# A change to a kernel

A Trainium2 kernel in raw Bass. Each change is traced through the code before it is run; then its result is given, and at the end why.

## The inputs

From the reference program:

~~~python
D_MODEL = 1024
BATCH = 1
SEQ = 256
DEPTH = 1
D_RNN = 1024
RNN_BLOCKS = 8
RNN_BLOCK_W = D_RNN // RNN_BLOCKS
CONV_W = 4
LRU_C = 8.0
N_HEADS = 8
HEAD_DIM = 128
D_ATTN = N_HEADS * HEAD_DIM
ROT_DIM = HEAD_DIM // 4
ROPE_THETA = 500000.0
DILATED_GROUPS = ((128, 1), (512, 4), (2048, 16))
NEG_INF = -1e30
IN_WIDTHS = (D_RNN, D_RNN, D_ATTN, D_ATTN, D_ATTN, D_ATTN, D_MODEL, D_MODEL)
D_IN = sum(IN_WIDTHS)
IN_SPLITS = [int(s) for s in np.cumsum(IN_WIDTHS)[:-1]]
NORM_EPS = 1e-6
DEPTH_2 = 2
PLE_DIM = 256
D_FF = 2816
EPS = 1e-6
ROPE_THETA_2 = 10000.0
RET_THETA = 10000.0
N_NORMS = 7
A_HEADS = 4
A_DK = 128
A_DV = 128
A_CHUNK = 64
B_Q_HEADS = 8
B_KV_HEADS = 2
B_HEAD_DIM = 64
B_WINDOW = 128
B_BLOCK = 128
C_HEADS = 4
C_DK = 256
C_DV = 512
C_CHUNK = 128
N_EVEN = (DEPTH_2 + 1) // 2
N_ODD = DEPTH_2 // 2
A_KW = A_HEADS * A_DK
A_VW = A_HEADS * A_DV
B_QW = B_Q_HEADS * B_HEAD_DIM
B_KW = B_KV_HEADS * B_HEAD_DIM
EVEN_IN = 2 * A_KW + 2 * A_VW + B_QW + 2 * B_KW
def setup_inputs(seed=0):
    out = dict(first_inputs(seed))
    for name, value in second_inputs(seed + 1).items():
        if name != "x":
            out[name + "_2"] = value
    return out
def setup_inputs(seed=0):
    import zlib
    import numpy as np
    out = dict(_drawn_inputs(seed))
    spreads = {}
    factors = {'g_norm': 8.0,
     'b_mod': 4.484,
     'b_gate': 27.388,
     'conv_b': 7.419,
     'b_a': 63.762,
     'b_x': 50.495,
     'hgrn_lb_2': 6.031}
    for name, (base, spread) in spreads.items():
        noise = np.random.default_rng([zlib.crc32(name.encode()), seed]).standard_normal(out[name].shape)
        drawn = base * np.exp(spread * noise) if base else spread * noise
        out[name] = __import__('jax').numpy.asarray(drawn.astype(out[name].dtype))
    for name, factor in factors.items():
        out[name] = (out[name] * factor).astype(out[name].dtype)
    return out
~~~

## The kernel

This version passes the check below. Parts that the changes do not touch are left out, as marked.

~~~python
import math
from contextlib import ExitStack
import numpy as np
import concourse.bass as bass
from concourse import mybir
from concourse.alu_op_type import AluOpType as ALU
F32 = mybir.dt.float32
F32R = mybir.dt.float32r
I32 = mybir.dt.int32
ACT = mybir.ActivationFunctionType
AX_X = mybir.AxisListType.X
P = 128
SEQ, D = 256, 1024
TOK = SEQ // P
KC = D // P
UNIT = 2048
RING = 4
BANK = 512
EPS = 1e-6
NEG = -1e30
HEADS, HD = 8, 128
ROT1 = HD // 4
CONV_W = 4
LRU_C = 8.0
FF = 2816
FF_TILES = FF // 256
FF_FIRST, FF_LAST = 2, FF_TILES - 1
FF_LOOPS = (FF_LAST - FF_FIRST) // 2 - 1
FF_CHUNKS = FF // P
PLE = 256
A_HEADS, A_CHUNK = 4, 64
B_HEADS, B_HD, B_KV = 8, 64, 2
C_HEADS, C_DK, C_DV = 4, 256, 512
FREQ1, FREQB, FREQC = ROT1 // 2, B_HD // 2, C_DK // 2
FREQS = FREQ1 + FREQB + FREQC
ROPE1 = slice(0, FREQ1)
ROPEB = slice(FREQ1, FREQ1 + FREQB)
ROPEC = slice(FREQ1 + FREQB, FREQS)
N_MOD1, N_MOD2 = 8, 4
U_IN, U_OUT = 32, 12
U_GATE = 20
U_FFN_IN, U_FFN_OUT = 2 * FF_TILES, FF_CHUNKS // 2
U_EVEN_OUT, U_EVEN, U_ODD_IN, U_ODD_OUT = 4, 17, 24, 8
U_TOTAL = U_IN + U_OUT + 4 * (U_FFN_IN + U_FFN_OUT) + U_EVEN + U_ODD_IN + U_ODD_OUT + 2 * 4
R_TOTAL = U_TOTAL + N_MOD1 + N_MOD2
def raw_of(u):
    return u + N_MOD1 + (N_MOD2 if u >= U_GATE else 0)
def loads_of(u):
    return raw_of(u) - N_MOD1
G_XZ0, G_Q, G_K, G_V, G_ZA, G_XZ1, G_GR, G_GA, G_OA, G_OR, G_WO = range(11)
SLOTS = 8 * 11
HEAD_SLOT = 38
CONV = ((11, 12, 13), (51, 52, 53))
GATE_R, GATE_I, DECAY, GATED = (17, 57), (20, 59), (20, 60), (21, 61)
RECURRENCE, KEPT, MULT, SCAN = (25, 61), (25, 65), (27, 67), (28, 67)
# ... lines 56 to 63 stand in the diff
SWA_MIXES = (15, 17, 20, 22)
ODD_Q, ODD_K, ODD_G0, ODD_G1, ODD_V0, ODD_V1, ODD_O0, ODD_O1 = range(8)
RET_TURNS, RET_MIXES = (43, 48, 52, 57), (38, 43, 48, 52)
RET_SQUARES, RET_OUT = (39, 44, 48, 53), (41, 46, 50, 55)
ODD_TURNS = {7: 0, 12: 1, 15: 0, 20: 1}
ODD_HEADS = {23: (0, 1), 25: (2, 3)}
COL, _at = {}, 0
for _name, _n in (("c", 8), ("g_norm", 8), ("b_mod", 16), ("conv_w", 32), ("conv_b", 8), ("b_a", 8),
                  ("b_x", 8), ("lam", 8), ("lb", 8)):
    COL[_name] = _at
    _at += _n
N_COLS = _at
SETUP = N_COLS + 8 + FREQS + P
def build(nc, io):
    with ExitStack() as ctx:
        def sem(name):
            return ctx.enter_context(nc.semaphore(name))
        base = [(nc.sbuf_usable_end - nc.sbuf_bytes_remaining + 31) // 32 * 32]
        def placed(name, shape, dtype, at):
            return nc.alloc_sbuf_tensor_at(name, shape, dtype, offset=at)
        def sb(name, shape, dtype=F32):
            at = base[0]
            base[0] += (4 * int(np.prod(shape[1:])) + 31) // 32 * 32
            assert base[0] <= nc.sbuf_usable_end, (name, base[0], nc.sbuf_usable_end)
            return placed(name, shape, dtype, at)
        raw = sb("raw", [P, RING, UNIT])
        whi = sb("whi", [P, RING, UNIT], F32R)
        wlo = sb("wlo", [P, RING, UNIT], F32R)
        mod_raw = placed("mod_raw", [P, N_MOD1, UNIT], F32, base[0] - 8 * RING * UNIT)
        h = sb("h", [P, TOK, D])
        xn = sb("xn", [P, TOK, D])
        feeds = sb("feeds", [P, 2, KC, SEQ], F32R)
        feed_hi, feed_lo = feeds[:, 0, :, :], feeds[:, 1, :, :]
        g_at = base[0]
        gpre = sb("gpre", [P, D])
        gpost = sb("gpost", [P, D])
        bgate = placed("bgate", [P, 2 * D], F32, g_at)
        sin_t = sb("sin_t", [P, TOK, FREQS])
        cos_t = sb("cos_t", [P, TOK, FREQS])
        c_act = sb("c_act", [P, KC])
        mod = sb("mod", [P, 16])
        scale_g = sb("scale_g", [P, KC])
        sp8 = sb("sp8", [P, KC])
        nsp8 = sb("nsp8", [P, KC])
        lb = sb("lb", [P, A_HEADS])
        om_lb = sb("om_lb", [P, A_HEADS])
        lb_m1 = sb("lb_m1", [P, A_HEADS])
        pos_f = sb("pos_f", [P, 4])
        mhalf = sb("mhalf", [P, A_HEADS])
# ... lines 113 to 128 left out
        tiny = sb("tiny", [P, 10, KC])
# ... lines 130 to 161 left out
        sz = sb("sz", [P, KC, SEQ])
        full = placed("full", [P, KC, SEQ], F32, sz_at)
# ... lines 164 to 181 left out
        ones = sb("ones", [P, P])
# ... lines 183 to 226 left out
        qcT = sb("qcT", [P, KC, SEQ])
        kcT = sb("kcT", [P, KC, SEQ])
        feed2_hi = placed("feed2_hi", [P, KC, SEQ], F32R, pool_at)
        feed2_lo = placed("feed2_lo", [P, KC, SEQ], F32R, pool_at + 4 * KC * SEQ)
# ... lines 231 to 235 left out
        acc = [ctx.enter_context(nc.psum_tensor(f"acc{t}", [P, 2 * BANK], F32)) for t in range(TOK)]
# ... lines 237 to 241 left out
        loaded = [sem(f"loaded{i}") for i in range(RING)]
# ... lines 243 to 246 left out
        hi_ready = sem("hi_ready")
# ... lines 248 to 251 left out
        mod_columns = sem("mod_columns")
        shift_part, scale_part = sem("shift_part"), sem("scale_part")
        columns_read = sem("columns_read")
# ... lines 255 to 285 left out
        gate_zeroed, gate_bias = sem("gate_zeroed"), sem("gate_bias")
        gateb_ready, gateb_moved = sem("gateb_ready"), sem("gateb_moved")
        silu_done = sem("silu_done")
        v_ready = sem("v_ready")
        ret_mixed, ret_taken = sem("ret_mixed"), sem("ret_taken")
        aux_ready, aux_read = sem("aux_ready"), sem("aux_read")
        f_sig, logs_ready, b_ready = sem("f_sig"), sem("logs_ready"), sem("b_ready")
        ea_ready, ebd_in, keys_ready = sem("ea_ready"), sem("ebd_in"), sem("keys_ready")
        sink_in, sink_exp = sem("sink_in"), sem("sink_exp")
        even_consts, swa_scored, swa_max, swa_p = sem("even_consts"), sem("swa_scored"), sem("swa_max"), sem("swa_p")
        swa_mixed, pt_ready, q_silu, hgrn_out = sem("swa_mixed"), sem("pt_ready"), sem("q_silu"), sem("hgrn_out")
        sq_ready, sqm_ready, rstdm_ready, silu_ready, gated = (
            sem("sq_ready"), sem("sqm_ready"), sem("rstdm_ready"), sem("silu_ready"), sem("gated"))
        gate_scaled, hid_made, hid_split = sem("gate_scaled"), sem("hid_made"), sem("hid_split")
        rest_copied = sem("rest_copied")
        ple_gate, ple_mul, ple_hi, ple_lo = sem("ple_gate"), sem("ple_mul"), sem("ple_hi"), sem("ple_lo")
        ple_done, ple_out = sem("ple_done"), sem("ple_out")
        def lanes(t):
            return slice(P * t, P * t + P)
        def wait_rest(engine, u, it=None):
            engine.wait_ge(lo_ready, u + 1 if it is None else it * RING + (u + 1))
        def mod_source(half, r):
            pair, part = r // 2, slice(D * (r % 2), D * (r % 2) + D)
            if half == 0:
                return mod_raw[:, pair, part]
            return mod_raw[:, RING + 2 + pair, part] if pair < 2 else mod_more[:, pair - 2, part]
        def by_kind(ap, half):
            return ap.rearrange("p (s f) -> p s f", s=2)[:, :, 4 * half:4 * half + 4]
        def mod_count(half, r):
            return half * len(MOD_DVE[0]) + MOD_DVE[half].index(r) + 1
        MODS_USED = len(MOD_DVE[0]) + len(MOD_DVE[1])
        def wait_gate_used(engine, r):
            engine.wait_ge(mod_used, MODS_USED + r + 1)
        def by_two(ap):
            return ap.rearrange("p (i n) -> p i n", i=2)
        def chunks(ap, n=4):
            return [ap[:, P * i:P * i + P] for i in range(n)]
        gates_at = []
        block = ctx.enter_context(nc.Block())
        @block.scalar
        def _(act):
            n = {"u": 0, "e": [0, 0], "first": 0, "used": 0, "tb": 0, "ss": 0, "h": 0, "ple": 0, "mix": 0, "pre": 0,
                 "scaled": 0, "made": 0}
            def hi(times=1, it=None):
                for _ in range(times):
                    u = n["u"]
                    n["u"] += 1
                    if u >= U_TOTAL:
                        return
# ... lines 335 to 341 stand in the diff
                    act.activation(whi[:, u % RING, :], raw[:, u % RING, :], ACT.Copy).then_inc(hi_ready, 1)
            def sums(t, units=RING, it=None):
                n["e"][t] += 1
                if t == 0:
                    n["first"] += 1
                    act.wait_ge(first_sums, n["first"] if it is None else it + n["first"])
                else:
                    n["used"] += units
                    act.wait_ge(unit_used, n["used"] if it is None else it * RING + n["used"])
            def mix():
                n["mix"] += 1
                act.wait_ge(mix_ready, n["mix"])
            def square_sum(src, junk):
                i = n["ss"] % 4
                n["ss"] += 1
                act.activation(junk, src, ACT.Square, accum_out=ss[:, i:i + 1]).then_inc(ss_ready, 1)
            def pre_square(t, junk):
                act.activation(junk, h[:, t, :], ACT.Square, accum_out=pre_ss[:, t:t + 1]).then_inc(pre_sums, 1)
            def pre_scale(t):
                n["pre"] += 1
                act.wait_ge(pre_rstd, n["pre"])
            def next_turn(it=None):
                b, k = n["tb"] % 2, n["tb"] // 2
                n["tb"] += 1
                act.wait_ge(turned[b], (0 if it is None else it) + (k + 1))
                return b
            def feed(dst, t, parts=2):
                for i in range(parts):
                    b = next_turn()
                    act.activation(dst[:, 4 * i:4 * i + 4, lanes(t)],
                                   turn[:, b, :].rearrange("p (c s) -> p c s", c=4), ACT.Copy).then_inc(fed_hi, 1)
            def after_h():
                n["h"] += 1
                act.wait_ge(h_ready, n["h"])
            def load_gains(dst, src, signal):
                act.dma_start(dst[:, :], src.partition_broadcast(P)).then_inc(signal, 16)
            def first_rows():
                act.wait_ge(rstd_ready, 1)
                act.activation(xn[:, 0, :], h[:, 0, :], ACT.Copy, scale=rs[:, 0:1]).then_inc(x_staged[0], 1)
            def first_feed(half, t):
                b = next_turn()
                act.wait_ge(mod_done, half + 1)
                for c in range(4):
                    f = 4 * half + c
                    act.activation(full[:, f, lanes(t)], turn[:, b, P * c:P * c + P], ACT.Identity,
                                   bias=mod[:, f:f + 1], scale=scale_g[:, f:f + 1])\
                        .then_inc(moved[b] if c == 3 else first_full, 1)
                act.wait_ge(first_full, 3 * (2 * half + t + 1))
                act.wait_ge(moved[b], half + 1)
                part = (slice(None), slice(4 * half, 4 * half + 4), lanes(t))
                act.activation(feed_hi[part], full[part], ACT.Copy).then_inc(fed_hi, 1)
            act.wait_ge(setup_loaded, 16)
            act.activation(c_act[:, :], cols[:, COL["c"]:COL["c"] + KC], ACT.Silu).then_inc(c_ready, 1)
            act.wait_ge(x_loaded[0], 16)
            square_sum(h[:, 0, :], xn[:, 0, :])
# ... lines 397 to 405 stand in the diff
            first_feed(1, 1)
            def block1_sums(g, t):
                if g in (G_Q, G_K):
                    sums(t)
                    act.activation(xn[:, t, :], acc[t][:, :], ACT.Copy).then_inc(acc_free[t], 1)
                elif g == G_V:
                    sums(t)
                    act.activation(v1[:, t, :], acc[t][:, :], ACT.Copy).then_inc(acc_free[t], 1)
                elif g in (G_XZ0, G_XZ1):
                    sums(t)
                    act.activation(xn[:, t, 0:BANK], acc[t][:, 0:BANK], ACT.Copy).then_inc(staged_act, 1)
                    act.activation(xn[:, t, BANK:D], acc[t][:, BANK:D], ACT.Silu).then_inc(acc_free[t], 1)
                elif g == G_ZA:
                    sums(t)
                    act.activation(yat[:, t, :], acc[t][:, :], ACT.Silu).then_inc(acc_free[t], 1)
                elif g in (G_GR, G_GA):
                    sums(t)
                    act.wait_ge(acc_free[t], n["e"][t])
                    dst = sgr if g == G_GR else sga
                    act.activation(dst[:, t, :], dst[:, t, :], ACT.Sigmoid).then_inc(gates_ready, 1)
                elif g == G_OA:
                    sums(t)
                    act.wait_ge(rnn_out, 2)
                    act.activation(feed_hi[:, :, lanes(t)], sz[:, :, lanes(t)], ACT.Copy).then_inc(rnn_fed_hi, 1)
                elif g == G_OR:
                    sums(t)
                elif g == G_WO:
                    sums(t)
                    after_h()
                    square_sum(h[:, t, :], xn[:, t, :])
            def block1_turned(g, t):
                if g in (G_Q, G_K):
                    n["tb"] += 1
                    b = next_turn()
                    dst = qT if g == G_Q else kT
                    act.activation(dst[:, 4:8, lanes(t)], turn[:, b, :].rearrange("p (c s) -> p c s", c=4),
                                   ACT.Copy).then_inc(moved[b], 1)
                elif g in (G_XZ0, G_XZ1):
                    b = next_turn()
                    if g == G_XZ1 and t == 0:
                        act.wait_ge(rnn_out, 1)
                    act.activation(xr[:, :, CONV_W - 1 + P * t:CONV_W - 1 + P * t + P],
                                   turn[:, b, :].rearrange("p (c s) -> p c s", c=4), ACT.Copy).then_inc(moved[b], 1)
                    n["tb"] += 1
                    if t == TOK - 1:
                        half = 0 if g == G_XZ0 else 1
                        act.wait_ge(moved[b], n["tb"] // 2)
                        act.wait_ge(pads_ready, 1)
                        for c in range(4):
# ... lines 455 to 498 left out
            for s in range(SLOTS + 1):
                g, j = s // 8, s % 8
                if s == SLOTS:
                    hi()
                if s == HEAD_SLOT + 2 * (HEADS - 1):
                    head_exp(HEADS - 1)
                if s == 8 * (G_GA + 1):
                    hi()
# ... lines 507 to 517 left out
                if j in (5, 6, 7) or (j == 0 and 0 < s < SLOTS and g != G_GA + 1):
                    hi()
# ... lines 520 to 554 left out
            def ffn(second, layer):
# ... lines 556 to 577 left out
                def tile_hi(j, it=None):
                    n["made"] += 1
                    act.wait_ge(hid_made, n["made"] if it is None else it * 2 + n["made"])
                    at = slice(2 * j, 2 * j + 2) if it is None else bass.ds(it * 4 + 2 * j, 2)
                    act.activation(hid_hi[:, at, :], hid[:, :, 0, :], ACT.Copy).then_inc(fed_hi, 1)
                def tile_done(j, it=None):
                    hi(1, it)
                    tile_rest(1, it)
                    hi(1, it)
# ... lines 587 to 618 left out
                hi(3)
                n["tb"] += 1
                hidden(0)
                hi()
# ... lines 623 to 638 left out
                hi(3)
                if not second and layer == 0:
                    embed(0)
                hi()
                hi(3)
                for t in range(TOK):
                    sums(t, units=U_FFN_OUT)
                    square_sum(acc[t][:, :], xn[:, t, :])
                    if t == 0:
                        hi()
# ... lines 649 to 652 left out
                    if t == 0:
                        hi(3)
            def embedding(layer):
# ... lines 656 to 673 left out
                hi(2)
                if not layer:
# ... lines 676 to 679 left out
                    hi()
                    square_half(0)
                else:
                    hi()
# ... lines 684 to 693 left out
                hi()
            def mixer_end(units, junk):
                for t in range(TOK):
                    sums(t, units)
                    square_sum(acc[t][:, :], xn[:, t, :])
                    if t == 0:
                        hi()
# ... lines 701 to 703 left out
                    if t == 0:
                        hi(3)
            def even():
# ... lines 707 to 771 left out
                hi(2)
                embed(1)
                hi()
                evacuate_swa(1)
                hi()
                probs(0)
                forget_query(0)
                hi()
                probs_turned(0)
                probs(1)
                hi()
                hi()
# ... lines 784 to 786 left out
                hi()
# ... lines 788 to 798 left out
                hi()
# ... lines 800 to 807 left out
                hi(2)
# ... lines 809 to 813 left out
                hi()
# ... lines 815 to 823 left out
                hi()
                fed("h0", 0, 0)
                hi()
# ... lines 827 to 829 left out
                hi()
                feed(feed_hi, 0)
                hi()
# ... lines 833 to 836 left out
                hi()
                after_h()
                pre_square(1, ymix[:, 1, :])
            def odd():
# ... lines 841 to 866 left out
                for s in range(8 * ODD_O1 + 2):
# ... lines 868 to 875 left out
                    if s == 53:
                        hi()
# ... lines 878 to 881 left out
                    if s != 53 and g < ODD_O1 and j in (5, 6, 7) or j == 0 and g:
                        hi()
# ... lines 884 to 899 left out
        def _(sp):
# ... lines 901 to 907 left out
            sp.dma_start(raw[:, 0, :], io["units"][N_MOD1]).then_inc(loaded[0], 16)
            sp.dma_start(mod_raw[:, RING + 2, :], io["units"][4]).then_inc(mod_loaded[4], 16)
            sp.dma_start(raw[:, 1, :], io["units"][N_MOD1 + 1]).then_inc(loaded[1], 16)
# ... lines 911 to 913 left out
            for j in (2, 3):
                sp.dma_start(raw[:, j, :], io["units"][N_MOD1 + j]).then_inc(loaded[j], 16)
# ... lines 916 to 919 left out
            with sp.Fori(0, U_GATE // RING - 1) as it:
                for j in range(RING):
                    wait_rest(sp, j, it)
                    sp.dma_start(raw[:, j, :], io["units"][bass.ds(it * RING + (N_MOD1 + RING + j), 1)][0])\
                        .then_inc(loaded[j], 16)
            for j in range(N_MOD2):
                wait_rest(sp, U_GATE - RING + j)
                sp.dma_start(raw[:, j, :], io["units"][N_MOD1 + U_GATE + j]).then_inc(loaded[j], 16)
            for j in range(RING):
                wait_gate_used(sp, j)
                sp.dma_start(raw[:, j, :], io["units"][raw_of(U_GATE) + j]).then_inc(loaded[j], 16)
            with sp.Fori(0, U_TOTAL // RING - U_GATE // RING - 1) as it:
                for j in range(RING):
                    wait_rest(sp, U_GATE + j, it)
                    sp.dma_start(raw[:, j, :], io["units"][bass.ds(it * RING + (raw_of(U_GATE) + RING + j), 1)][0])\
                        .then_inc(loaded[j], 16)
            for u in range(U_TOTAL // RING * RING, U_TOTAL):
                wait_rest(sp, u - RING)
                sp.dma_start(raw[:, u % RING, :], io["units"][raw_of(u)]).then_inc(loaded[u % RING], 16)
# ... lines 939 to 946 left out
        def _(pool):
# ... lines 948 to 952 left out
            def rstd(times=1):
                for _ in range(times):
# ... lines 955 to 988 left out
            pool.memset(ones[:, :], 1.0)
# ... lines 990 to 1023 left out
        def _(dve):
# ... lines 1025 to 1032 left out
            def lo(times=1, it=None):
                for _ in range(times):
# ... lines 1035 to 1038 left out
                    dve.wait_ge(hi_ready, u + 1 if it is None else it * RING + (u + 1))
                    dve.tensor_tensor(wlo[:, u % RING, :], raw[:, u % RING, :],
                                      whi[:, u % RING, :].bitcast(F32), ALU.subtract).then_inc(lo_ready, 1)
# ... lines 1042 to 1093 left out
                    ins = dve.scalar_tensor_tensor(h[:, t, halves[half]], out[:, halves[half]], r, h[:, t, halves[half]],
                                                   ALU.mult, ALU.add)
                    if not next_norm:
                        ins.then_inc(normed, 1)
                    else:
                        if half == 0:
                            mark(ins)
                            settle()
                        else:
                            ins.then_inc(h_ready, 1)
                            n["h"] += 1
                            dve.wait_ge(h_ready, n["h"])
                        pre(t, half)
            def rotate(t, heads, half, table, a, b, width):
                x = xn[:, t, 0:heads * width].rearrange("p (a d) -> p a d", a=heads)[:, :, 0:2 * half]\
                    .rearrange("p a (i f) -> p a i f", i=2)
                cos4 = cos_t[:, t, table].rearrange("p (a i f) -> p a i f", a=1, i=1)
                sin3 = sin_t[:, t, table].rearrange("p (a f) -> p a f", a=1)
                mark(dve.tensor_tensor(a[:, :, :, :], x, cos4.to_broadcast([P, heads, 2, half]), ALU.mult))
                mark(dve.scalar_tensor_tensor(b[:, :, 0, :], x[:, :, 1, :], -1.0,
                                              sin3.to_broadcast([P, heads, half]), ALU.mult, ALU.mult))
                mark(dve.tensor_tensor(b[:, :, 1, :], x[:, :, 0, :], sin3.to_broadcast([P, heads, half]), ALU.mult))
                settle()
                dve.tensor_tensor(x, a[:, :, :, :], b[:, :, :, :], ALU.add).then_inc(staged_dve, 1)
            dve.wait_ge(setup_loaded, 16)
            lam = cols[:, COL["lam"]:COL["lam"] + KC]
            mark(dve.tensor_scalar(tiny[:, 0, :], lam, -1.0, None, ALU.mult))
            settle()
            dve.tensor_tensor(tiny[:, 1, :], tiny[:, 0, :], lam, ALU.max).then_inc(lam_abs, 1)
            dve.tensor_tensor(tiny[:, 9, 0:A_HEADS], cols[:, COL["lb"]:COL["lb"] + A_HEADS],
                              cols[:, COL["lb"] + A_HEADS:COL["lb"] + 2 * A_HEADS], ALU.subtract).then_inc(lam_abs, 1)
            n["rs"] += 1
            def mod_products(half, rows):
                dst, kinds = mod_part[:, D * half:D * half + D], ((0, BANK), (BANK, D))
                for r in rows:
                    dve.wait_ge(mod_loaded[4 * half + r // 2], 16)
                    src, c = mod_source(half, r), c_act[:, r:r + 1]
                    if r == MOD_DVE[half][0]:
                        dve.tensor_scalar(dst, src, c, None, ALU.mult).then_inc(mod_used, 1)
                    elif r < KC - 1:
                        dve.scalar_tensor_tensor(dst, src, c, dst, ALU.mult, ALU.add).then_inc(mod_used, 1)
                    else:
                        for (a, b), signal in zip(kinds, (shift_part, mod_used)):
                            dve.scalar_tensor_tensor(dst[:, a:b], src[:, a:b], c, dst[:, a:b], ALU.mult, ALU.add)\
                                .then_inc(signal, 1)
                    if r < KC - 1:
                        dve.wait_ge(mod_used, mod_count(half, r))
            def mod_begun(half):
                seen = len(MOD_PE[0]) * half
# ... lines 1143 to 1149 stand in the diff
                    if i < len(MOD_PE[half]) - 1:
                        mark(ins)
                        settle()
                    else:
                        ins.then_inc(columns_read, 1)
                dve.wait_ge(columns_read, half + 1)
            def mod_ended(half):
                dve.wait_ge(mod_summed, half + 1)
                mark(dve.tensor_tensor(by_kind(mod[:, :], half),
                                       aux[:, 1, KC * half:KC * half + KC].rearrange("p (s f) -> p s f", s=2),
                                       by_kind(mod[:, :], half), ALU.add))
                settle()
                part = slice(4 * half, 4 * half + 4)
                dve.scalar_tensor_tensor(scale_g[:, part], mod[:, KC + 4 * half:KC + 4 * half + 4], 1.0,
                                         cols[:, COL["g_norm"] + 4 * half:COL["g_norm"] + 4 * half + 4],
                                         ALU.add, ALU.mult).then_inc(mod_done, 1)
            def first_rest(half, t):
                n["tb"] += 1
                n["fed"] += 1
                dve.wait_ge(fed_hi, n["fed"])
                part = (slice(None), slice(4 * half, 4 * half + 4), lanes(t))
                dve.tensor_tensor(feed_lo[part], full[part], feed_hi[part].bitcast(F32), ALU.subtract)\
                    .then_inc(first_fed, 1)
            dve.wait_ge(c_ready, 1)
            mod_products(0, MOD_DVE[0])
            mod_begun(0)
# ... lines 1176 to 1183 stand in the diff
            mod_begun(1)
            lo()
            mod_ended(1)
            dve.wait_ge(mod_used, MODS_USED)
            lo()
            first_rest(1, 0)
            lo()
            first_rest(1, 1)
            def angles():
                mark(dve.tensor_copy(pos_f[:, :], pos_i[:, 0:4]))
                settle()
                for t in range(TOK):
                    mark(dve.tensor_scalar(ang[:, t, ROPE1], invf[:, ROPE1], pos_f[:, t:t + 1], None, ALU.mult))
                    mark(dve.tensor_scalar(ang[:, t, FREQ1:], invf[:, FREQ1:], pos_f[:, TOK + t:TOK + t + 1], None,
                                           ALU.mult))
                settle()
            def reduced(table, shift):
                two_pi, parts = 2 * math.pi, []
                rest = two_pi
                for _ in range(3):
                    scale = 2.0 ** (7 - math.floor(math.log2(rest)))
                    parts.append(math.floor(rest * scale) / scale)
                    rest -= parts[-1]
                parts.append(rest)
                big = 1.5 * 2.0 ** 23
                mark(dve.tensor_scalar(trn[:, :, :], ang[:, :, :], 1.0 / two_pi, shift, ALU.mult, ALU.add))
                settle()
                mark(dve.tensor_scalar(trn[:, :, :], trn[:, :, :], big, big, ALU.add, ALU.subtract))
                settle()
                src = ang
                for part in parts:
                    mark(dve.scalar_tensor_tensor(red[:, :, :], trn[:, :, :], -part, src[:, :, :], ALU.mult, ALU.add))
                    settle()
                    src = red
                if shift:
                    mark(dve.tensor_scalar(red[:, :, :], red[:, :, :], math.pi / 2, None, ALU.add))
                    settle()
                dve.tensor_scalar(table[:, :, :], red[:, :, :], 3.1415925, -3.1415925, ALU.min, ALU.max)\
                    .then_inc(angles_ready, 1)
            def small_columns():
                dve.wait_ge(lam_exp, 1)
                e, z, z2, q = (tiny[:, k, :] for k in (2, 5, 6, 7))
                mark(dve.tensor_scalar(z, e, 2.0, None, ALU.add))
                settle()
                mark(dve.reciprocal(z, z))
                settle()
                mark(dve.tensor_tensor(z, z, e, ALU.mult))
                settle()
                mark(dve.tensor_tensor(z2, z, z, ALU.mult))
# ... lines 1233 to 1271 left out
            def block1_sums(g, t):
# ... lines 1273 to 1278 left out
                elif g in (G_GR, G_GA):
                    sums(t)
                    dve.wait_ge(scores_ready, HEADS)
                    dst, at = (sgr, 0) if g == G_GR else (sga, D)
                    dve.tensor_tensor(dst[:, t, :], acc[t][:, :], bgate[:, at:at + D], ALU.add)\
# ... lines 1284 to 1404 left out
            for s in range(SLOTS + 1):
# ... lines 1406 to 1451 left out
                if s in MOD2_UNITS:
                    r = MOD2_UNITS.index(s)
                    dve.wait_ge(gate_bias, 16)
                    dve.wait_ge(loaded[r], 16 * (U_GATE // RING + 1))
                    for c in range(2):
                        ins = dve.scalar_tensor_tensor(gate_part[:, :], raw[:, r, D * c:D * c + D],
# ... lines 1458 to 1469 left out
            def ffn(second, layer):
# ... lines 1471 to 1502 left out
                def tile_lo(j, it=None):
                    n["fed"] += 1
                    dve.wait_ge(fed_hi, n["fed"] if it is None else it * 2 + n["fed"])
                    at = slice(2 * j, 2 * j + 2) if it is None else bass.ds(it * 4 + 2 * j, 2)
                    dve.tensor_tensor(hid_lo[:, at, :], hid[:, :, 0, :], hid_hi[:, at, :].bitcast(F32), ALU.subtract)\
# ... lines 1508 to 1860 left out
        def _(pe):
# ... lines 1862 to 1873 left out
            def wide(u, i, t, it=None):
                s, out = u % RING, acc[t][:, BANK * (i // 2):BANK * (i // 2) + BANK]
                for k in range(4):
                    c, w = 4 * (i % 2) + k, slice(BANK * k, BANK * k + BANK)
                    rounded(out, feed_hi[:, c, lanes(t)], feed_lo[:, c, lanes(t)], whi[:, s, w], c == 0)
                rest(u, t, it)
                for k in range(4):
                    c, w = 4 * (i % 2) + k, slice(BANK * k, BANK * k + BANK)
                    last = pe.matmul(out, feed_hi[:, c, lanes(t)], wlo[:, s, w], start=False, stop=c == KC - 1)
                return last
            def narrow(u, t):
                s, out = u % RING, acc[t][:, BANK:BANK + 256]
                for c in range(KC):
                    rounded(out, feed_hi[:, c, lanes(t)], feed_lo[:, c, lanes(t)], whi[:, s, 256 * c:256 * c + 256], c == 0)
                rest(u, t)
                for c in range(KC):
                    last = pe.matmul(out, feed_hi[:, c, lanes(t)], wlo[:, s, 256 * c:256 * c + 256], start=False,
                                     stop=c == KC - 1)
                return last
            def deep(u, i, t, xh, xl, chunk, first, last):
                s = u % RING
                for k in range(2):
                    for half in range(2):
                        w = slice(D * k + BANK * half, D * k + BANK * half + BANK)
                        rounded(acc[t][:, BANK * half:BANK * half + BANK], xh[:, chunk + k, lanes(t)],
                                xl[:, chunk + k, lanes(t)], whi[:, s, w], first and k == 0)
# ... lines 1900 to 1906 left out
            def unit(u, t, it=None):
                if t == 0:
                    pe.wait_ge(hi_ready, u + 1 if it is None else it * RING + (u + 1))
# ... lines 1910 to 1916 left out
                    ins.then_inc(first_sums, 1)
            def turns(parts, it=None):
                b, k = n["tb"] % 2, n["tb"] // 2
                n["tb"] += 1
                if k:
                    pe.wait_ge(moved[b], k if it is None else it + k)
                for i, part in enumerate(parts):
                    last = pe.transpose(turn[:, b, P * i:P * i + P], part, ident[:, :])
                last.then_inc(turned[b], 1)
            def all_moved(it=None):
                for use in (n["tb"] - 1, n["tb"] - 2):
                    pe.wait_ge(moved[use % 2], use // 2 + 1 if it is None else it + (use // 2 + 1))
            def feed_rows(rows, signal=None, name=None):
                if signal is not None:
                    n[name] += 1
                    pe.wait_ge(signal, n[name])
                turns(chunks(rows[:, 0:BANK]))
                turns(chunks(rows[:, BANK:D]))
            def feed_normed(rows):
                for half in (rows[:, 0:BANK], rows[:, BANK:D]):
                    n["normed"] += 1
                    pe.wait_ge(normed, n["normed"])
                    turns(chunks(half))
            def hooked(count, i, t):
                return i == (count - 2 if count == RING and t == 1 else count - 1)
            def group_wide(kinds, hooks, it=None):
                u0 = n["u"]
                n["u"] += len(kinds)
                for t in range(TOK):
                    ready(t, it)
                    for i, kind in enumerate(kinds):
                        if hooked(len(kinds), i, t):
                            hooks[t]()
                        unit(u0 + i, t, it)
                        ins = wide(u0 + i, i, t, it) if kind == "wide" else narrow(u0 + i, t)
                        ends(ins, t, i == len(kinds) - 1)
                    if t == 0 and len(kinds) and hooks[2] is not None:
                        hooks[2]()
            def group_deep(count, xh, xl, chunk, first, last, hooks):
                u0 = n["u"]
                n["u"] += count
                for t in range(TOK):
                    if first:
                        ready(t)
                    for i in range(count):
                        if hooked(count, i, t) and hooks[t] is not None:
                            hooks[t]()
                        unit(u0 + i, t)
                        ins = deep(u0 + i, i, t, xh, xl, chunk + 2 * i, first and i == 0, last and i == count - 1)
# ... lines 1966 to 1978 stand in the diff
                for f in range(KC):
                    if f == KC // 2:
                        pe.wait_ge(mod_used, mod_count(half, KC - 1))
                    at = KC * half + f
                    last = pe.matmul(aux[:, 1, at:at + 1], mod_part[:, D * half + P * f:D * half + P * f + P],
                                     ones[:, 0:1], start=True, stop=True)
                last.then_inc(mod_summed, 1)
            def first_turns(half, t):
                pe.wait_ge(x_staged[t], 1)
                turns(chunks(xn[:, t, BANK * half:BANK * half + BANK]))
            def wide_part(u, i, t, rest):
                s = u % RING
                for k in range(4):
                    c = 4 * (i % 2) + k
                    w, out = slice(BANK * k, BANK * k + BANK), acc[t][:, BANK * (i // 2):BANK * (i // 2) + BANK]
                    if rest:
                        last = pe.matmul(out, feed_hi[:, c, lanes(t)], wlo[:, s, w], start=False, stop=False)
                    else:
# ... lines 1997 to 2015 stand in the diff
            wide_part(1, 2, 0, False)
            mod_sums(1)
            wide_part(1, 2, 1, False)
            pe.wait_ge(lo_ready, 2)
            for t in range(TOK):
                ends(wide_part(1, 2, t, True), t, False)
            keys_turned = []
            def block1_turns(g, t):
                if g in (G_Q, G_K):
                    feed_rows(xn[:, t, :], staged_dve, "dve")
                    if g == G_K and t == 1:
                        keys_turned.append(n["tb"] // 2)
                elif g in (G_XZ0, G_XZ1):
                    n["act"] += 1
                    pe.wait_ge(staged_act, n["act"])
                    turns(chunks(xn[:, t, 0:BANK]))
                    pe.wait_ge(acc_free[t], g + 1)
                    turns(chunks(xn[:, t, BANK:D]))
                elif g == G_GA:
                    pe.wait_ge(mixed_read, HEADS)
                    feed_rows(yat[:, t, :])
                elif g == G_OR:
                    feed_rows(xn[:, t, :], staged_dve, "dve")
                elif g == G_WO:
                    feed_normed(xn[:, t, :])
            def gates(half, which):
                pe.wait_ge(block1_loaded, 16 * 4)
                pe.wait_ge(conv_done, half + 1)
                for pair in range(2):
                    b, k = n["tb"] % 2, n["tb"] // 2
                    n["tb"] += 1
                    pe.wait_ge(moved[b], k)
                    for c in range(2):
                        last = pe.matmul(turn[:, b, SEQ * c:SEQ * c + SEQ], w_ax[:, half, which, 2 * pair + c, :],
                                         xc[:, 2 * pair + c, :], start=True, stop=True)
                    last.then_inc(turned[b], 1)
            def head_scores(i):
                if i == 0:
                    for b in range(2):
                        pe.wait_ge(moved[b], keys_turned[0])
                else:
                    pe.wait_ge(scores_read, i)
                if i >= 2:
                    pe.wait_ge(mixed_read, i - 1)
                pe.matmul(aux[:, 0, 0:P], qT[:, i, 0:P], kT[:, i, 0:P], start=True, stop=True)
                pe.matmul(aux[:, 0, P:3 * P], qT[:, i, P:SEQ], kT[:, i, :], start=True, stop=True)\
                    .then_inc(scores_ready, 1)
            def head_turns(i):
                pe.wait_ge(probs_ready, i + 1)
# ... lines 2065 to 2082 left out
            for s in range(4, SLOTS):
# ... lines 2084 to 2099 left out
                if s == GATEB_SLOT:
                    pe.wait_ge(mixed_read, HEADS)
                    wait_gate_used(pe, N_MOD2 - 1)
                    for b in range(2):
                        last = pe.matmul(aux[:, b, :], ones[:, :], gate_part[:, BANK * b:BANK * b + BANK],
# ... lines 2105 to 2124 left out
            def ffn(second, layer):
# ... lines 2126 to 2131 left out
                def turned_unit(u, half, c, it):
                    s = u % RING
                    for b in range(2):
                        both = acc[c][:, BANK * b:BANK * b + BANK]
                        for k in range(4):
                            kc, at = 4 * half + k, BANK * k + SEQ * b + P * c
                            pe.matmul(both, whi[:, s, at:at + P], feeds[:, :, kc, :], start=kc == 0, stop=False)
                        if b == 0:
                            rest(u, c, it)
                        for k in range(4):
                            kc, at = 4 * half + k, BANK * k + SEQ * b + P * c
                            ins = pe.matmul(both[:, 0:SEQ], wlo[:, s, at:at + P], feed_hi[:, kc, :], start=False,
                                            stop=kc == KC - 1)
# ... lines 2145 to 2163 left out
                with pe.Fori(0, FF_LOOPS) as it:
                    for _ in range(2):
# ... lines 2166 to 2177 left out
            def embedding(layer):
# ... lines 2179 to 2193 left out
                if layer:
                    for half in range(2):
                        for i in range(RING):
                            s = (u0 + i) % RING
                            for k in range(2):
                                w = slice(D * k + BANK * half, D * k + BANK * half + BANK)
                                ins = three(acc[1][:, BANK * half:BANK * half + BANK], feed_hi[:, 2 * i + k, lanes(1)],
                                            feed_lo[:, 2 * i + k, lanes(1)], whi[:, s, w], wlo[:, s, w],
# ... lines 2202 to 2208 left out
            def even():
# ... lines 2210 to 2231 left out
                def swa_scores(k):
# ... lines 2233 to 2240 left out
                    for cols, q, keys in ((slice(0, P), slice(0, P), slice(0, P)),
                                          (slice(P, 3 * P), slice(P, 2 * P), slice(0, 2 * P))):
                        for j in range(2):
                            at = slice(B_HD * j, B_HD * j + B_HD)
                            last = pe.matmul(aux[:, j, cols], qbT[at, k, q], kbT[at, keys], start=False,
# ... lines 2246 to 2293 left out
                def embed(u, t):
                    s = u % RING
                    for k in range(2):
                        for half in range(2):
                            w = slice(D * k + BANK * half, D * k + BANK * half + BANK)
                            done = three(aux[:, half, :], pT_hi[0][:, k, lanes(t)], pT_lo[0][:, k, lanes(t)],
                                         whi[:, s, w], wlo[:, s, w], k == 0, k == 1)
# ... lines 2301 to 2307 left out
                swa, hgrn = ([[(kind, at + k, k, t) for k in range(2)] for t in range(TOK)]
                             for kind, at in (("out_swa", 13), ("out_hgrn", 15)))
# ... lines 2310 to 2453 left out
def constants():
# ... lines 2455 to 2460 left out
    count = ((c - s >= 0) & (c - s <= 128)).astype(np.int64)
    for r in (4, 16):
        count += (c - s >= 0) & ((c - s) % r == 0)
    bias1 = np.where(count > 0, np.log(np.maximum(count, 1)), NEG)
# ... lines 2465 to 2478 left out
def kernel(**inputs):
# ... lines 2480 to 2486 left out
    half = [slice(0, BANK), slice(BANK, D)]
# ... lines 2488 to 2498 left out
    even_kv = even_in[:, 5 * kw:].reshape(KC, P, 256).transpose(1, 0, 2).reshape(1, P, UNIT)
# ... lines 2500 to 2545 left out
~~~

## The check

Each version is built for the chip and then run in the instruction-level simulator with its race detector on. The run must end, and the outputs must be finite and agree with the reference within bounds. A version can fail by a data race, a semaphore race, a deadlock, NaN or inf, wrong values, a read of memory that it has not written, or a refusal by the build. The simulator fills memory that was never written with NaN and refuses most reads of bytes that still belong to an earlier tile.

## Change 1, to the kernel above

~~~diff
--- before.py
+++ after.py
@@ -56,8 +56,8 @@
 TABLES_SLOT, PARAMETERS_SLOT, COLUMNS_SLOT = 10, 12, 18
 MOD2_SLOT, MOD2_UNITS, GATEB_SLOT = 30, (33, 34, 35, 36), 74
 FIRST_ORDER = ((0, 0), (0, 1), (1, 0), (1, 1), (2, 0), (3, 0), (2, 1), (3, 1))
-MOD_PE = ((0, 2), (0,))
-MOD_DVE = ((1, 3, 4, 5, 6, 7), (1, 2, 3, 4, 5, 6, 7))
+MOD_PE = ((0, 2, 4), (0,))
+MOD_DVE = ((1, 3, 5, 6, 7), (1, 2, 3, 4, 5, 6, 7))
 EVEN_TURNS = ("q0 k0 q1 k1 f0 g0 p0 p4 p1 p5 f1 g1 p2 p6 p3 p7 s0 s1 h0 h1").split()
 SWA_SCORES = (11, 13, 15, 17)
 SWA_TURNS = (14, 16, 19, 21)
@@ -335,7 +335,7 @@
                     more = 0 if it is None else it
                     act.wait_ge(loaded[u % RING], more * 16 + 16 * (loads_of(u) // RING + 1))
                     if u < RING:
-                        act.wait_ge(mod_columns, min(u + 1, 2))
+                        act.wait_ge(mod_columns, min(u + 1, 3))
                         act.wait_ge(mod_used, mod_count(0, 2 * u + 1))
                     else:
                         act.wait_ge(unit_used, more * RING + (u - RING + 1))
@@ -397,9 +397,10 @@
             first_rows()
             act.wait_ge(x_loaded[1], 16)
             square_sum(h[:, 1, :], xn[:, 1, :])
-            hi()
+            n["u"] += 1
             first_feed(0, 0)
             first_feed(0, 1)
+            act.wait_ge(hi_ready, 1)
             hi(2)
             first_feed(1, 0)
             hi()
@@ -1143,7 +1144,7 @@
                 dve.wait_ge(mod_columns, seen + len(MOD_PE[half]))
                 before = by_kind(cols[:, COL["b_mod"]:COL["b_mod"] + 2 * KC], half)
                 for i in range(len(MOD_PE[half])):
-                    at = 2 * KC * half + KC * i
+                    at = 4 * KC * half + KC * i
                     ins = dve.tensor_tensor(by_kind(mod[:, :], half),
                                             aux[:, 0, at:at + KC].rearrange("p (s f) -> p s f", s=2), before, ALU.add)
                     before = by_kind(mod[:, :], half)
@@ -1176,8 +1177,11 @@
             r = next_rstd()
             dve.tensor_scalar(xn[:, 1, :], h[:, 1, :], r, None, ALU.mult).then_inc(x_staged[1], 1)
             mod_ended(0)
+            dve.wait_ge(loaded[0], 16)
+            dve.wait_ge(mod_columns, 1)
+            dve.tensor_copy(whi[:, 0, :], raw[:, 0, :]).then_inc(hi_ready, 1)
+            first_rest(0, 0)
             lo()
-            first_rest(0, 0)
             mod_products(1, MOD_DVE[1][0:1])
             first_rest(0, 1)
             mod_products(1, MOD_DVE[1][1:])
@@ -1966,13 +1970,15 @@
                         ends(ins, t, last and i == count - 1)
                     if t == 0 and hooks[2] is not None:
                         hooks[2]()
-            def mod_column(half, i):
+            def mod_column(half, i, pace=0):
                 r = MOD_PE[half][i]
                 pe.wait_ge(mod_loaded[4 * half + r // 2], 16)
                 for f in range(KC):
-                    at = 2 * KC * half + KC * i + f
+                    at = 4 * KC * half + KC * i + f
                     last = pe.matmul(aux[:, 0, at:at + 1], mod_source(half, r)[:, P * f:P * f + P], c_act[:, r:r + 1],
                                      start=True, stop=True)
+                    if pace and f % pace == 1:
+                        paced(1)
                 last.then_inc(mod_columns, 1)
             def mod_sums(half):
                 pe.wait_ge(shift_part, half + 1)
@@ -1997,19 +2003,28 @@
                         pe.matmul(out, feed_hi[:, c, lanes(t)], whi[:, s, w], start=(c == 0), stop=False)
                         last = pe.matmul(out, feed_lo[:, c, lanes(t)], whi[:, s, w], start=False, stop=False)
                 return last
+            def paced(count):
+                for _ in range(count):
+                    pe.matmul(acc[1][:, BANK:BANK + P], ones[:, :], ones[:, :], start=True, stop=True)
             pe.wait_ge(pads_ready, 1)
+            paced(12)
             pe.wait_ge(c_ready, 1)
-            mod_column(0, 0)
-            mod_column(0, 1)
+            mod_column(0, 0, 2)
+            mod_column(0, 1, 2)
+            paced(4)
+            mod_column(0, 2)
             first_turns(0, 0)
+            paced(3)
             mod_sums(0)
             first_turns(0, 1)
-            pe.wait_ge(columns_read, 1)
-            mod_column(1, 0)
+            paced(8)
             for t in range(TOK):
                 pe.wait_ge(first_fed, t + 1)
                 unit(0, t)
                 ends(wide(0, 0, t), t, False)
+                if t == 0:
+                    pe.wait_ge(columns_read, 1)
+                    mod_column(1, 0)
             for t in range(TOK):
                 first_turns(1, t)
             pe.wait_ge(hi_ready, 2)
~~~

### Trace

1. The hunks, in order.
 - `MOD_PE`/`MOD_DVE`: row 4 of half 0 moves from DVE to PE. This alters `mod_count`, `MODS_USED`, the `mod_columns` totals and the mod columns in `aux` bank 0.
 - ACT `hi`: the `mod_columns` bound becomes `min(u + 1, 3)`.
 - ACT prologue: the first `hi()` becomes `n["u"] += 1`, and `act.wait_ge(hi_ready, 1)` is added before `hi(2)`.
 - DVE `mod_begun` and PE `mod_column`: the stride becomes `4 * KC * half`. `mod_column` also gains `pace`.
 - DVE prologue: a `tensor_copy` makes `whi` slot 0 and increments `hi_ready`. `first_rest(0, 0)` now precedes `lo()`.
 - PE prologue: `paced` matmuls go to `acc[1]` columns 512..639, `mod_column(0, 2)` is new, and `mod_column(1, 0)` moves after unit 0, t=0.

2. Which bytes does row 4 occupy, and who overwrites them? `mod_raw` starts at `base[0] - 8 * RING * UNIT`. `whi` and `wlo` take 4·RING·UNIT bytes each, so `mod_raw` starts where `whi` starts: pairs 0..3 are `whi` slots 0..3 and pairs 4..7 are `wlo` slots 0..3. Row 4 of half 0 is pair 2, in `whi` slot 2. ACT writes that slot at u=2 after `mod_columns >= min(3,3) = 3` and `mod_used >= mod_count(0, 5)`. With `MOD_DVE[0] = (1,3,5,6,7)`, that count is 3, which is row 5's increment. Column 3 is `mod_column(0, 2)`, since half 1's column comes fourth on PE.
 - u=1 needs `mod_columns` 2 (row 2) and `mod_used` 2 (row 3).
 - u=3 needs `mod_used` 5, which is row 7 after row 6.
 Every reader of each slot is covered.

3. Other counts. Half 0 gives 5 `mod_used` increments and half 1 gives 7, so `MODS_USED` is 12. `mod_sums(1)` waits for `mod_count(1, 7)` = 5+7 = 12. `wait_gate_used` is relative to `MODS_USED`. `mod_begun(0)` waits `mod_columns` 3, and `mod_begun(1)` waits `seen + 1` = 4. PE increments exactly four times. The products loop still starts at `MOD_DVE[0][0]` = 1 and ends with row 7, which signals `shift_part`. The counts agree.

4. `aux` columns. Half 0 uses 0..7, 8..15 and 16..23; half 1 uses 32..39. Under the old stride half 1 would have begun at 16, on top of the third column; writer and reader both moved to 32. Every column matmul has `start=True`; the Trainium skill (PSUM) says such a matmul clears status bits over the bank and leaves data it does not write, so earlier columns survive. The `mod_begun(0)` chain adds i=0,1,2, with `settle()` between them and `columns_read` on i=2. Rows 0, 2 and 4 from PE plus 1, 3, 5, 6 and 7 from `mod_part` make eight rows, each once.

5. Can PE and DVE meet on a PSUM bank? DVE reads `aux` bank 0 in `mod_begun(0)` only after all three columns. PE's next write there is `mod_column(1, 0)`, behind `pe.wait_ge(columns_read, 1)`. In between PE writes `turn`, `acc` and `aux[:, 1, ...]`. `mod_ended(0)` reads `aux` index 1 after `mod_summed`, and `mod_sums(1)` waits `shift_part` 2, which DVE gives only after that read. `mod_begun(1)` reads after column four, when the PE prologue writes no more of index 0. No collision here.

6. `paced` writes `acc[1][:, 512:640]`, the second bank of `acc[1]`. `wide(0, 0, t)` has i=0, so it writes the first bank. The second bank's real group begins at `wide_part(1, 2, 1, False)` with `start=(c == 0)`, and every `paced` call precedes unit 0. The group is thus opened afresh, and matmuls complete in program order. No ACT or DVE read of `acc[1]` can come earlier, since `sums(t)` waits on unit signals. The operands are F32 in SBUF, 128×128, and 128 columns fit a bank.

7. Is `ones` written before `paced(12)`? The writer is `pool.memset(ones[:, :], 1.0)`. PE has `pe.wait_ge(pads_ready, 1)` first. The `pads_ready` increment stands in left-out lines. The columns read only DMA-loaded `mod_raw` and ACT's `c_act`, and `SETUP`'s P extra columns suggest that `ident` arrives by DMA. So the wait at the head of PE has an evident purpose only if it covers `ones`, which `mod_sums` reads. That is probable, but not closed by a printed line.

8. `pace` inside `mod_column`: at f=7, 7 % 2 == 1, so a paced matmul is emitted before `last.then_inc(mod_columns, 1)`. `last` still names the f=7 column matmul, because `paced` does not rebind it, so the increment belongs to the right instruction. `mod_column(0, 2)` has pace 0 and short-circuits before the modulo.

9. The DVE copy. `whi[:, 0, :]` held rows 0 and 1. Row 0 is closed by `dve.wait_ge(mod_columns, 1)`. Row 1 is DVE's own read, followed by its wait on `mod_used` 1. The source is closed by `dve.wait_ge(loaded[0], 16)`. `raw` slot 0 is refilled only after `lo_ready` 1, and `lo()` for u=0 waits `hi_ready >= 1`, which also fences DVE's copy from its own read. The output is float32r, written by DVE as `wlo` and `feed_lo` already are. Source and destination are disjoint, so the VectorE page's overlap warning about two-port mode does not apply. The low part is the remainder of whatever rounding the copy does.

10. Could two engines' `hi_ready` increments be confused? DVE gives 1. ACT waits `hi_ready` 1 before `hi(2)` gives 2 and 3, so the increments are ordered. ACT's u counter was advanced by hand, so `hi(2)` makes units 1 and 2, and PE's wait for 2 means ACT's first. ACT's later overwrite of slot 0 at u=4 waits for `loaded[0]` 32 and `unit_used` 1, behind the same fence. The waits lost with the removed `hi()` are `mod_columns` 1, `mod_used` 1 and `loaded[0]`. `first_feed` itself waits `mod_done`, which follows the first two, and it does not read `raw`.

11. Is there a cycle? DVE's copy depends on DMA and PE's first column only. ACT's `first_feed(0, 0)` needs `turned` and `mod_done` 1, both before or independent of the copy. DVE's `first_rest(0, 0)` needs `fed_hi` 1 from it, then `lo()` gives `lo_ready` 1. PE unit 0, t=0 needs `first_fed` 1, `hi_ready` 1 and `lo_ready` 1, all available before DVE reaches `mod_begun(1)`. PE then issues `mod_column(1, 0)` without waiting for `first_fed` 2. `mod_begun(1)` gets its fourth column, after which `lo()` for unit 1 follows. ACT's wait on `hi_ready` 1 comes after both half-0 feeds and is met by then. No cycle.

12. The late `mod_column(1, 0)` reads pair 6, in `wlo` slot 2. DVE writes that slot at `lo()` for u=2, after `mod_begun(1)` waited for `mod_columns` 4. Slots 0 and 1 of `wlo` hold no mod row in use (`mod_source` uses only pairs 6 and 7 there). This closes.

13. Weighing: the riskiest new access is DVE's write of `whi` slot 0, closed by `dve.wait_ge(mod_columns, 1)` together with ACT's `act.wait_ge(hi_ready, 1)`. The residual doubt is whether the unseen `pads_ready` increment follows the `ones` memset; if it did not, a race on `ones` would come first. The forecast is a pass.

Verdict before the run: it passes the check (chance of passing: 88 in 100).

### Result

The version passed the check. It also gave the right result on a Trainium2 chip.

## Why change 1 passed

A near version failed with a semaphore race:

~~~text
SemaphoreRace: Activation (I-204) increments semaphore 114:hi_ready from 1 to 2 and is not ordered after DVE (I-2116)'s wait for it >= 1, which can be met by DVE (I-2112) (incremented it to 1) and also by this update: on hardware the wait may pass after either.
~~~

From that version to this one:

~~~diff
--- before.py
+++ after.py
@@ -401,4 +401,5 @@
             first_feed(0, 0)
             first_feed(0, 1)
+            act.wait_ge(hi_ready, 1)
             hi(2)
             first_feed(1, 0)
~~~

The place most easily broken is `hi_ready`, which two engines now increment. DVE makes unit 0 with `dve.tensor_copy(whi[:, 0, :], raw[:, 0, :]).then_inc(hi_ready, 1)`, while ACT skips it with `n["u"] += 1` and makes units 1 and 2 in `hi(2)`. DVE's `lo()` and PE's `unit(0, t)` both take `hi_ready >= 1` to mean that slot 0 is written.

Without the added wait, ACT's gates before unit 1 (`loaded[1]`, `mod_columns` 2, `mod_used` 2, and `mod_done` 1 in the feeds) do not include the copy. ACT's increment could therefore arrive first. The message says this: I-204's update can meet I-2116's wait, as can I-2112's. Likely I-2112 is the copy and I-2116 the wait in `lo()`.

`act.wait_ge(hi_ready, 1)` puts every ACT increment after the copy's, so any value of at least 1 implies slot 0 is done. For the two increments of 1 that the message names, the one that the wait does not count must be ordered after that wait or after the one that it counts. On a chip, as the message says, the wait may pass on either update; the near version was not run there, and an early read of slot 0 is not shown, since `first_rest(0, 0)` stands on DVE between the copy and `lo()`, and the `first_fed` 1 that PE waits for stands behind the copy on DVE's queue. The passing version's right result on a chip is reported.

The trace in hindsight. The forecast was right, and by the right cause: step 10 found that "ACT waits `hi_ready` 1 before `hi(2)` gives 2 and 3".

Step 11 has a false statement: "DVE's copy depends on DMA and PE's first column only". On DVE's queue the copy also stands behind `mod_ended(0)`, which waits `mod_summed` 1 from PE's `mod_sums(0)`. In turn PE's `first_turns(0, 0)` before it needs ACT's `first_rows()`. No cycle follows, since none of these waits for the copy. The same step says that ACT's wait on `hi_ready` 1 "is met by then"; nothing orders the copy before the end of the two feeds, as the near version's message shows, so the wait may block, and it ends because the copy waits for neither feed.

Step 7 rested on left-out lines and a guess about `pads_ready`. The passing run, with race detection and unwritten-memory checks, settles in the simulator that `ones` was written before `paced(12)`.

To carry over. When the first unit's conversion moves to another engine but keeps its shared counting semaphore, check that the first engine's next increment is ordered after the moved one, or after every wait that counts the moved one, so that the count still names the unit that is ready.
